# A change to a kernel

A Trainium2 kernel in raw Bass. Each change is traced through the code before it is run; then its result is given, and at the end why.

## The inputs

From the reference program:

~~~python
D_MODEL = 1024
BATCH = 1
SEQ = 256
DEPTH = 2
D_MIX = D_MODEL
HEAD_DIM = 64
RET_HEADS = 4
RET_WIDTH = RET_HEADS * HEAD_DIM
RET_CHUNK = 128
ROPE_BASE = 10000.0
NSA_HEADS = 8
NSA_KV_HEADS = 2
NSA_GROUP = NSA_HEADS // NSA_KV_HEADS
NSA_WIDTH = NSA_HEADS * HEAD_DIM
NSA_KV_WIDTH = NSA_KV_HEADS * HEAD_DIM
CMP_LEN = 32
CMP_STRIDE = 16
SEL_LEN = 64
N_SELECT = 16
WINDOW = 512
NSA_QBLOCK = 64
N_BRANCH = 3
FORCE_SCORE = 1.0e4
LRU_WIDTH = D_MIX - RET_WIDTH - NSA_WIDTH
LRU_BLOCKS = 4
LRU_BLOCK_DIM = LRU_WIDTH // LRU_BLOCKS
CONV_WIDTH = 4
LRU_C = 8.0
DEEPNORM_ALPHA = (2.0 * DEPTH) ** 0.25
DEEPNORM_BETA = (8.0 * DEPTH) ** -0.25
LN_EPS = 1e-5
IN_SIZES = (RET_WIDTH,) * 4 + (NSA_WIDTH,) + (NSA_KV_WIDTH,) * 6 + (NSA_WIDTH, NSA_HEADS * N_BRANCH, LRU_WIDTH, LRU_WIDTH)
D_IN = sum(IN_SIZES)
IN_SPLIT_POINTS = tuple(int(v) for v in np.cumsum(IN_SIZES)[:-1])
N_MIXERS = 2
DSW_GROUPS = ((128, 1), (512, 4), (2048, 16))
DSW_N_GROUPS = len(DSW_GROUPS)
def setup_inputs(seed=0):
    out = dict(first_inputs(seed))
    for name, value in second_inputs(seed + 1).items():
        if name != "x":
            out[name + "_2"] = value
    return out
def setup_inputs(seed=0):
    import zlib
    import numpy as np
    out = dict(_drawn_inputs(seed))
    spreads = {}
    factors = {'nsa_cmp_pos': 4.6,
     'lru_conv_b': 4.727,
     'lru_b_a': 8.0,
     'lru_b_x': 8.0,
     'norm_mix_2': 6.167,
     'norm_ffn_2': 3.516,
     'a_q_gain_2': 8.0,
     'a_k_gain_2': 8.0,
     'b_q_gain_2': 8.0,
     'b_k_gain_2': 8.0}
    for name, (base, spread) in spreads.items():
        noise = np.random.default_rng([zlib.crc32(name.encode()), seed]).standard_normal(out[name].shape)
        drawn = base * np.exp(spread * noise) if base else spread * noise
        out[name] = __import__('jax').numpy.asarray(drawn.astype(out[name].dtype))
    for name, factor in factors.items():
        out[name] = (out[name] * factor).astype(out[name].dtype)
    return out
~~~

## The kernel

This version passes the check below. Parts that the changes do not touch are left out, as marked.

~~~python
import math
from contextlib import ExitStack
import numpy as np
import concourse.bass as bass
from concourse import mybir
S = 256
TT = S // 128
D = 1024
KD = D // 128
HD = 64
LAYERS = 2
D_IN = 3352
# ... lines 13 to 16 left out
NEG = -1.0e30
# ... lines 18 to 23 left out
def shape_constants():
# ... lines 25 to 33 left out
    causal = np.where(c <= 128 + p, 0.0, NEG)
# ... lines 35 to 47 left out
    for kind, ok in enumerate([(dist >= 0) & (dist <= 128), (dist >= 0) & (dist % 4 == 0),
                               (dist >= 0) & (dist % 16 == 0), dist >= 0]):
        hot[bucket, kind, np.arange(384)] = 1.0
        hot[32, kind] = np.where(ok, 0.0, NEG)
    f = lambda a: np.ascontiguousarray(a, dtype=np.float32)
    return {"c_rope": f(rope), "c_decay": f(decay), "c_causal": f(causal), "c_cmp_mask": f(cmp_mask),
            "c_cmp_any": f(cmp_any), "c_head_of": f(head_of), "c_half_of": f(half_of), "c_hot": f(hot),
            "c_ident": f(np.eye(128)), "c_rep": f(rep)}
def build(nc, dram, out):
    F = mybir.dt.float32
# ... lines 58 to 104 left out
        before = sum(d["last"] for d in BLOCKS[:b])
# ... lines 106 to 126 left out
    with ctx:
        def sb(name, shape, dt=F):
            return ctx.enter_context(nc.sbuf_tensor(name, shape, dt))
        def sem(name):
            return ctx.enter_context(nc.semaphore(name))
# ... lines 132 to 138 left out
        ident = sb("ident", [128, 128])
        rope = sb("rope", [128, 2, TT, HD // 2])
        decay = sb("decay", [128, RET_HEADS, S])
        causal = sb("causal", [128, S])
# ... lines 143 to 220 left out
        ps = [ctx.enter_context(nc.psum_tensor(f"ps{i}", [128, 512], F)) for i in (0, 1)]
        ps23 = ctx.enter_context(nc.psum_tensor("ps23", [128, 1024], F))
        ps4, ps5, ps6, ps7 = [ctx.enter_context(nc.psum_tensor(f"ps{i}", [128, 512], F)) for i in (4, 5, 6, 7)]
# ... lines 224 to 226 left out
        bias_vec = nc.dram_tensor("bias_vec", [4, 16, 384], F, kind="Internal").ap()
# ... lines 228 to 231 left out
        acc_ready = sem("acc_ready")
        acc_free = [sem("acc_free0"), sem("acc_free1")]
# ... lines 234 to 311 left out
        def t_bank(ph, u, g):
            return (ps4, ps5, ps[0])[g] if ph == 2 else tr_bank[u % 2]
        def stage_plan(ph, p):
            first = p < 2
            b23 = (ps4, ps5) if first else (ps[0], ps[1])
# ... lines 317 to 334 left out
        def _(sp):
# ... lines 336 to 351 left out
        def _(pool):
# ... lines 353 to 372 left out
            pool.dma_start(ident[:, :], dram["c_ident"]).then_inc(ident_in, 16)
# ... lines 374 to 377 left out
            with nc.allow_non_contiguous_dma(reason="vectors of one element per partition"):
                pool.dma_start(hot[0:33], dram["c_hot"]).then_inc(hot_in, 16)
                pool.dma_start(relb[0:32, :], dram["rel_bias_2"]).then_inc(relb_in, 16)
                for dst, src in ((rope, "c_rope"), (decay, "c_decay"),
                                 (causal, "c_causal"), (cmp_mask, "c_cmp_mask"), (cmp_any, "c_cmp_any"),
# ... lines 383 to 432 left out
        def _(pe):
# ... lines 434 to 442 left out
            def tokens(b, half, ks):
# ... lines 444 to 446 left out
                o = ps[bank(b, half)][:, 0:n]
# ... lines 448 to 469 left out
            def features(b, j, halfway=None, before_last=None):
# ... lines 471 to 473 left out
                for f in range(4):
# ... lines 475 to 480 left out
                    o = ps[f // 2][:, (f % 2) * S:(f % 2) * S + S]
# ... lines 482 to 512 left out
            def gemms(name, count=None, halfway=None, after={}):
                for i, b in enumerate(blocks(name)[:count]):
# ... lines 515 to 533 left out
            def residual_acts(name, part):
                for t in range(TT):
                    pe.wait_ge(acc_free[t], free_count(last_block[name]) + part)
                    for i in (2 * part, 2 * part + 1):
                        for k in (0, 1):
                            mm = pe.transpose(act_bank[i][:, 128 * (2 * k + t):128 * (2 * k + t) + 128],
                                              x[:, t, 128 * (2 * i + k):128 * (2 * i + k) + 128], ident[:, :])
                        if t == TT - 1:
                            mm.then_inc(at_ps, 1)
            def normalized_acts(l, t):
                pe.wait_ge(ln_norm, TT * l + t + 1)
                for k in range(KD):
                    mm = pe.transpose(act_bank[2 * t + k // 4][:, 128 * (k % 4):128 * (k % 4) + 128],
                                      x[:, t, 128 * k:128 * k + 128], ident[:, :])
                    if k % 4 == 3:
                        mm.then_inc(at_ps, 1)
            def transpose_acts(a, src, kts, chunks=None):
                for i in range(kts // 2) if chunks is None else chunks:
                    if a == X0 and i % 2 == 0:
                        pe.wait_ge(x_in[i // 2], 16)
                    if a in (Y0, Y1):
                        pe.wait_ge(y_ready, 2 * (a == Y1) + (2 if i == 2 else 1))
                    if a in (DSW_Y, MOBA_Y):
                        pe.wait_ge(o_free, UNIT0[2 if a == DSW_Y else 3] // 4 + i + 1)
                    for q in range(4):
                        k, t = 2 * i + q // 2, q % 2
                        mm = pe.transpose(bank_of(a, i)[:, 128 * q:128 * q + 128],
                                          src[:, t, 128 * k:128 * k + 128], ident[:, :])
                    mm.then_inc(at_ps, 1)
            def retention_transposes(l):
                pe.wait_ge(rot_done, l + 1)
                for c in range(2):
                    for q in range(4):
                        p, t = q // 2, q % 2
                        mm = pe.transpose(tr_bank[c][:, 128 * q:128 * q + 128],
                                          rot[:, t, 256 * c + 128 * p:256 * c + 128 * p + 128], ident[:, :])
                    mm.then_inc(stg_ps, 1)
            def retention_scores(l, heads):
                pe.wait_ge(stg_a, STG0[l] // 2 + 4)
                pe.wait_ge(stg_d, STG0[l] // 2 + 4)
                for h in heads:
                    p, e = h // 2, 64 * (h % 2)
                    q = ret_T[e:e + 64, p, :]
                    k = ret_T[e:e + 64, 2 + p, :]
                    o = ps23[:, 512 * (h % 2):512 * (h % 2) + 384]
                    if h >= 2:
                        pe.wait_ge(rs_sb, RET_HEADS * l + h - 1)
                    pe.matmul(o[:, 0:S], k[:, 0:128], q[:, :], start=True, stop=True)
                    pe.matmul(o[:, S:384], k[:, 128:256], q[:, 128:256], start=True, stop=True).then_inc(rs_ps, 1)
            def retention_output(l):
                pe.wait_ge(cmp_o_used, l + 1)
                for h in range(RET_HEADS):
                    pe.wait_ge(rs_sb, RET_HEADS * l + h + 1)
                    v = lambda t: proj[:, t, COL["rv"] + 64 * h:COL["rv"] + 64 * h + 64]
                    o1 = ps6[:, 128 * h + 64:128 * h + 128]
                    pe.matmul(o1, ret_P[:, h, 128:256], v(0), start=True, stop=False)
                    pe.matmul(o1, ret_P[:, h, 256:384], v(1), start=False, stop=True)
                    mm = pe.matmul(ps6[:, 128 * h:128 * h + 64], ret_P[:, h, 0:128], v(0), start=True, stop=True)
                mm.then_inc(ro_ps, 1)
            def unit(ph, u, what):
                kind = ("nsa", "nsa", "dsw", "moba")[ph]
                gu = UNIT0[ph] + u
                parts = 3 if kind == "dsw" else 1
                if kind == "nsa":
                    br, h = u // 8, u % 8
                    e = 64 * (h // 4)
                    q = [nT[e:e + 64, h % 4, :]]
                    k = [nT[e:e + 64, 8 + br, :]]
                    c0 = COL[("nvs", "nvw")[br]] + e
                    v = [lambda t: proj[:, t, c0:c0 + 64]]
                    P, PT, slots = nsa_P, nsa_PT, 2
                else:
                    p, e = u // 2, 64 * (u % 2)
                    q = [stage[e:e + 64, p % 2, 2 * g, :] for g in range(parts)]
                    k = [stage[e:e + 64, p % 2, 2 * g + 1, :] for g in range(parts)]
                    if kind == "dsw":
                        v = [lambda t, g=g: qkv[:, t, 512 * (6 + g) + 64 * u:512 * (6 + g) + 64 * u + 64] for g in range(3)]
                    else:
                        v = [lambda t: qkv[:, t, 2048 + 64 * u:2048 + 64 * u + 64]]
                    P, PT, slots = big_P, big_PT, 4
                if what == "scores":
                    if kind == "dsw":
                        if u >= 1:
                            pe.wait_ge(ttr_done, gu)
                        for g in range(3):
                            pe.matmul(ps23[:, S * g:S * g + S], q[g][:, 128:256], k[g][:, :], start=True, stop=True)
                        for g in range(3):
                            mm = pe.matmul(ps7[:, 128 * g:128 * g + 128], q[g][:, 0:128], k[g][:, 0:128], start=True, stop=True)
                    else:
                        if u >= 2:
                            pe.wait_ge(ttr_done, gu - 1)
                        elif kind == "nsa":
                            pe.wait_ge(rs_sb, RET_HEADS * ph + 3 + u)
                        o = ps23[:, 512 * (u % 2):512 * (u % 2) + 384]
                        pe.matmul(o[:, 0:S], q[0][:, 128:256], k[0][:, :], start=True, stop=True)
                        mm = pe.matmul(o[:, S:384], q[0][:, 0:128], k[0][:, 0:128], start=True, stop=True)
                    mm.then_inc(s_ready, 1)
                if what == "transposes":
                    pe.wait_ge(p_ready, gu + 1)
                    for g in range(parts):
                        at = (S * g, S * g + 128, S * parts + 128 * g)
                        for i in range(3):
                            mm = pe.transpose(t_bank(ph, u, g)[:, 128 * i:128 * i + 128],
                                              P[:, u % 2, at[i]:at[i] + 128], ident[:, :])
                        mm.then_inc(t_ready, 1)
                if what == "output":
                    quad = gu // 4
                    o = ps6 if kind == "dsw" else (ps7, ps6)[quad % 2]
                    if u % 4 == 0 and kind == "dsw":
                        pe.wait_ge(o_free, quad)
                    elif u % 4 == 0 and quad >= 2:
                        pe.wait_ge(o_free, quad - 1)
                    if kind == "nsa" and u == 4:
                        pe.wait_ge(ro_used, ph + 1)
                    c = PCH0[ph] + parts * u
                    for g in range(parts):
                        engine, n = emptied_by(ph, u, g)
                        pe.wait_ge({"a": pt_a, "d": pt_d}[engine], n)
                    sl = lambda g: PT[:, (c - PCH0[ph] + g) % slots, :]
                    at = 128 * (u % 4)
                    for g in range(parts):
                        pe.matmul(o[:, at + 64:at + 128], sl(g)[:, 0:128], v[g](0), start=g == 0, stop=False)
                        pe.matmul(o[:, at + 64:at + 128], sl(g)[:, 128:256], v[g](1), start=False, stop=g == parts - 1)
                    for g in range(parts):
                        mm = pe.matmul(o[:, at:at + 64], sl(g)[:, 256:384], v[g](0), start=g == 0, stop=g == parts - 1)
                    if u % 4 == 3:
                        mm.then_inc(o_ready, 1)
            def stage_pair(ph, p):
                if p == 0:
                    pe.wait_ge(qk_norm, (6, 10)[ph - 2])
                plan = stage_plan(ph, p)
                for i, (bank, gs, c) in enumerate(plan):
                    if p < 2 and i >= 2:
                        s = STG0[ph] + len(plan) * p + i - 2
                        pe.wait_ge((stg_a, stg_d)[c], s // 2 + 1)
                    for j, g in enumerate(gs):
                        c0 = 512 * (3 * c + g) + 128 * p if ph == 2 else 1024 * c + 128 * p
                        for t in range(2):
                            at = S * j + 128 * t
                            mm = pe.transpose(bank[:, at:at + 128], qkv[:, t, c0:c0 + 128], ident[:, :])
                    mm.then_inc(stg_ps, 1)
            def staged(ph, p):
                s = STG0[ph] + len(stage_plan(ph, p)) * (p + 1)
                pe.wait_ge(stg_a, s // 2)
                pe.wait_ge(stg_d, s // 2)
            def attention_start(ph):
                unit(ph, 0, "scores")
                unit(ph, 1, "scores")
            def first_scores(ph):
                staged(ph, 0)
                unit(ph, 0, "scores")
            def second_scores(ph):
                unit(ph, 1, "scores")
                stage_pair(ph, 1)
            def attention(ph, units, hooks={}):
                pairs = units // 2 if ph >= 2 else 0
                if ph >= 2:
                    for half in range(2):
                        pe.wait_ge(acc_free[half], free_count(FIRST[("dswo", "mobao")[ph - 2]]))
                for u in range(units):
                    if pairs and u % 2 == 0 and u // 2 + 1 < pairs:
                        staged(ph, u // 2 + 1)
                    unit(ph, u, "transposes")
                    if u + 2 < units:
                        unit(ph, u + 2, "scores")
                    if pairs and u % 2 and (u + 3) // 2 < pairs:
                        if ph == 2:
                            for g in range(3):
                                engine, n = emptied_by(ph, u, g)
                                pe.wait_ge({"a": pt_a, "d": pt_d}[engine], n)
                        stage_pair(ph, (u + 3) // 2)
                    if u == units - 2 and ph != 2:
                        transpose_acts(Y_OF[ph], y, 0, (0,))
                    if u == units - 1:
                        transpose_acts(Y_OF[ph], y, 0, (1,) if ph != 2 else (0,))
                    unit(ph, u, "output")
                    if u in hooks:
                        hooks[u]()
            def nsa_transposes(l, chunks):
                s0 = STG0[l]
                before = FIRST[f"in{l}"] + (3 if chunks[-1] < 5 else 4)
                for half in range(2):
                    pe.wait_ge(acc_free[half], free_count(before))
                if l == 0:
                    pe.wait_ge(vec_sb, 1)
                for c in chunks:
                    if c == 2:
                        pe.wait_ge(k_dup_done, l + 1)
                    if c == 5:
                        pe.wait_ge(stg_d, s0 // 2 + 2)
                    for q in range(4 if c < 4 else 2):
                        i, t = q // 2, q % 2
                        if c < 2:
                            src = proj[:, t, COL["nq"] + 128 * (2 * c + i):COL["nq"] + 128 * (2 * c + i) + 128]
                        elif c < 4:
                            src = k_dup[:, c - 2, t, i, :]
                        else:
                            src = proj[:, t, COL[("nks", "nkw")[c - 4]]:COL[("nks", "nkw")[c - 4]] + 128]
                        mm = pe.transpose(nsa_bank[c][:, 128 * q:128 * q + 128], src, ident[:, :])
                    mm.then_inc(stg_ps, 1)
            def compress(l):
                pe.wait_ge(consts_in, 16 * 8)
                pe.wait_ge(cmp_blk, 2 * l + 2)
                for v in range(2):
                    for m in range(16):
                        mm = pe.matmul(ps23[0:32, 512 * v:512 * v + 64], blk[:, v, m, :], cw[:, v, m, :], start=m == 0, stop=m == 15)
                mm.then_inc(cmp_raw, 1)
            def compressed_operands(l):
                pe.wait_ge(cmp_tok, l + 1)
                pe.transpose(ps23[:, 0:32], k_c2[0:32].rearrange("p c n -> p (c n)"), ident[0:32, 0:32])
                pe.matmul(ps23[:, 512:576], rep[:, :], v_c[0:32], start=True, stop=True).then_inc(cmp_kv, 1)
            def compressed_scores(l):
                pe.wait_ge(cmp_kv_used, l + 1)
                for t in range(TT):
                    for p in range(4):
                        mm = pe.matmul(ps7[:, 128 * t + 32 * p:128 * t + 32 * p + 32],
                                       nT[:, p, 128 * t:128 * t + 128],
                                       k_bd.rearrange("p g n -> p (g n)"), start=True, stop=True)
                mm.then_inc(cmp_s, 1)
            def compressed_transposes(l):
                pe.wait_ge(cmp_p, l + 1)
                for t in range(TT):
                    mm = pe.transpose(ps4[:, 128 * t:128 * t + 128], cmp_L[:, 128 * t:128 * t + 128], ident[:, :])
                mm.then_inc(cmp_t, 1)
            def compressed_output(l):
                pe.wait_ge(cmp_pt, l + 1)
                for t in range(TT):
                    mm = pe.matmul((ps6, ps7)[t][:, :], cmp_PT[:, 128 * t:128 * t + 128],
                                   v_bd.rearrange("p h n -> p (h n)"), start=True, stop=True)
                mm.then_inc(cmp_o, 1)
            def hybrid(l):
                gemms(f"in{l}", 3)
                b = FIRST[f"in{l}"] + 4
                part(b - 1, 0)
                nsa_transposes(l, (0, 1, 2, 3, 4))
                part(b - 1, 1)
                part(b, 0)
                nsa_transposes(l, (5,))
                compress(l)
                part(b, 1)
                compressed_operands(l)
                part(b + 1, 0)
                compressed_scores(l)
                retention_transposes(l)
                part(b + 1, 1)
                retention_scores(l, (0, 1))
                compressed_transposes(l)
                part(b + 2, 0)
                compressed_output(l)
                retention_scores(l, (2, 3))
                part(b + 2, 1, before_last=lambda: attention_start(l))
                retention_output(l)
                attention(l, 16, {5: lambda: lru(l)})
            def lru(l):
                pe.wait_ge(small_in, SMALL)
                pe.wait_ge(lru_xc, 2 * l + 2)
                for half in range(2):
                    pe.wait_ge(acc_free[half], free_count(FIRST[f"out{l}"]))
                for i in range(2):
                    for c in range(2):
                        mm = pe.matmul(ps[i][:, S * c:S * c + S], gate_w[:, l, i, c, :],
# ... lines 795 to 815 left out
        def _(act):
# ... lines 817 to 831 left out
            def take(b, half):
# ... lines 833 to 840 left out
                if d["use"] == "proj":
                    dst = proj if d["name"].startswith("in") else qkv
                    if dst is proj and d["c0"] == COL["nq"]:
                        act.activation(dst[:, half, d["c0"]:d["c0"] + n].rearrange("p (j g d) -> p g j d", j=4, g=2),
                                       ps[at].rearrange("p (g j d) -> p g j d", j=4, g=2), ACT.Copy).then_inc(acc_free[at], 1)
                    else:
                        act.activation(dst[:, half, d["c0"]:d["c0"] + n], ps[at][:, 0:n], ACT.Copy,
                                       scale=1.0 if dst is proj else rstd[:, 0, half:half + 1]).then_inc(acc_free[at], 1)
                if d["use"] == "qk":
# ... lines 850 to 852 left out
                    act.activation(qkv[:, half, d["c0"]:d["c0"] + n], ps[at][:, :], ACT.Copy)
                    act.activation(sq[i % 2][:, half, :], ps[at][:, :], ACT.Square).then_inc(acc_free[at], 1)
                if d["use"] == "lru":
                    act.activation(lru_T[:, 2 * half:2 * half + 2, :].rearrange("p c n -> p (c n)"), ps[at][:, :], ACT.Copy).then_inc(acc_free[at], 1)
                if d["use"] == "relu2":
# ... lines 858 to 861 left out
                    act.activation(y[:, 0, 512 * (g % 2):512 * (g % 2) + 512], ps[at][:, :], ACT.Relu).then_inc(acc_free[at], 1)
# ... lines 863 to 895 left out
            def gemms(name, count=None, begin=None, also={}):
                for i, b in enumerate(blocks(name)[:count]):
# ... lines 898 to 946 left out
            def units(ph, n, hooks={}, start=None):
                kind = ("nsa", "nsa", "dsw", "moba")[ph]
                parts = 3 if kind == "dsw" else 1
                P, PT, slots = (nsa_P, nsa_PT, 2) if kind == "nsa" else (big_P, big_PT, 4)
# ... lines 951 to 1005 left out
            def hybrid(l):
# ... lines 1007 to 1033 left out
                units(l, 16, start="both")
# ... lines 1035 to 1038 left out
                units(l, 16, {5: lambda: splits(b + 2, 1), 6: lambda: [lru_gates(l, i) for i in range(3)], 8: lambda: lru_decay(l),
                              10: lambda: lru_root(l), 13: lambda: lru_operand(l)})
            def lru_gates(l, step):
                if step < 2:
                    act.wait_ge(lru_z, l + 1)
                    for c in range(2):
                        act.activation(lru_w[:, 1 + step, c, :], ps[step][:, S * c:S * c + S], ACT.Tanh,
# ... lines 1046 to 1087 left out
            gemms("dsw", begin=lambda: square_sums(0), also={(7, 0): lambda: units(2, DSW_HEADS, start="stage"), (7, 1): lambda: units(2, DSW_HEADS, start="first"),
                                                             (8, 0): lambda: units(2, DSW_HEADS, start="second")})
            units(2, DSW_HEADS)
# ... lines 1091 to 1094 left out
            gemms("moba", also={(0, 0): lambda: residual_rest(MOBA_U, 1, 2), (4, 1): lambda: units(3, MOBA_HEADS, start="stage"),
                                (5, 0): lambda: units(3, MOBA_HEADS, start="first"), (5, 1): lambda: units(3, MOBA_HEADS, start="second")})
            units(3, MOBA_HEADS)
# ... lines 1098 to 1102 left out
        def _(dve):
# ... lines 1104 to 1127 left out
            def take(b, half):
# ... lines 1129 to 1133 left out
                if d["use"] in ("deepnorm", "residual"):
                    dve.wait_ge(acc_ready, ready(b, half))
                    r = x[:, half, d["c0"]:d["c0"] + n]
                    if d["use"] == "deepnorm":
                        dve.scalar_tensor_tensor(out=r, in0=r, scalar=ALPHA, in1=ps[at][:, 0:n],
                                                 op0=ALU.mult, op1=ALU.add).then_inc(acc_free[at], 1)
                    else:
                        w = rstd[:, 1, half:half + 1] if d["name"].startswith("down") else 1.0
                        dve.scalar_tensor_tensor(out=r, in0=ps[at][:, 0:n], scalar=w, in1=r,
# ... lines 1143 to 1199 left out
            def gemms(name, count=None, begin=None, also={}):
                for i, b in enumerate(blocks(name)[:count]):
# ... lines 1202 to 1259 left out
            def units(ph, n, hooks={}, start=None):
                kind = ("nsa", "nsa", "dsw", "moba")[ph]
                parts = 3 if kind == "dsw" else 1
                P, PT, slots = (nsa_P, nsa_PT, 2) if kind == "nsa" else (big_P, big_PT, 4)
# ... lines 1264 to 1272 left out
                def logits(u):
# ... lines 1274 to 1277 left out
                    if kind == "nsa":
                        m1, m0 = causal[:, :], causal[:, 128:256]
                    else:
                        bu = u + (DSW_HEADS if kind == "moba" else 0)
# ... lines 1282 to 1284 left out
                    if kind == "dsw":
                        s1, s0 = ps23[:, 0:w1].rearrange("p (g n) -> p g n", g=3), ps7[:, 0:384].rearrange("p (g n) -> p g n", g=3)
                        o0 = P[:, u % 2, w1:w1 + 384].rearrange("p (g n) -> p g n", g=3)
                    else:
                        s1, s0 = [ps23[:, 512 * (u % 2) + a:512 * (u % 2) + b] for a, b in ((0, S), (S, 384))]
                        o0 = P[:, u % 2, S:384]
                        if kind == "moba":
                            m1, m0 = spread(bias_T[:, bu % 2, 255:256], [(-1, S)]), spread(bias_T[:, bu % 2, 127:128], [(-1, 128)])
                    o1 = P[:, u % 2, 0:w1]
                    if kind == "dsw":
# ... lines 1295 to 1304 left out
                def quad_output(u0):
# ... lines 1306 to 1309 left out
                    o = (ps6 if kind == "dsw" else (ps7, ps6)[quad % 2]).rearrange("p (h d) -> p h d", d=HD)
                    if kind == "nsa":
# ... lines 1312 to 1442 left out
            def hybrid(l):
# ... lines 1444 to 1471 left out
                units(l, 16, start="both")
# ... lines 1473 to 1477 left out
                units(l, 16, {0: norm[0], 1: norm[1], 2: lambda: lru_conv(l, 0), 3: lambda: lru_conv(l, 1), 4: norm[2],
# ... lines 1479 to 1493 left out
            def lru_gate(l):
                (xc, th_r, *_), (xf, _, ti, _, _, _, tg) = lru_views()
# ... lines 1496 to 1501 left out
            def lru_square(l):
                _, (_, _, _, af, tf, rf, _) = lru_views()
# ... lines 1504 to 1506 left out
            def lru_scan(l, c):
                (_, _, _, a, t, res, _), (_, _, ti, _, tf, rf, tg) = lru_views()
# ... lines 1509 to 1514 left out
            def lru_operand(l):
                _, (_, _, _, _, _, rf, _) = lru_views()
# ... lines 1517 to 1576 left out
            gemms("dsw", begin=lambda: rms(0), also={(7, 0): lambda: units(2, DSW_HEADS, start="stage"), (7, 1): lambda: units(2, DSW_HEADS, start="first"),
                                                     (8, 0): lambda: units(2, DSW_HEADS, start="second")})
            units(2, DSW_HEADS)
# ... lines 1580 to 1583 left out
            gemms("moba", also={(0, 0): lambda: residual_rest(MOBA_U, 1, 2), (4, 1): lambda: units(3, MOBA_HEADS, start="stage"),
                                (5, 0): lambda: units(3, MOBA_HEADS, start="first"), (5, 1): lambda: units(3, MOBA_HEADS, start="second")})
            units(3, MOBA_HEADS)
# ... lines 1587 to 1590 left out
def kernel(**inputs):
# ... lines 1592 to 1595 left out
    for name, a in [(n, inputs[n]) for n in PARAMS] + list(shape_constants().items()):
        a = np.ascontiguousarray(a)
        arrays[f"in_{name}"] = a
        dram[name] = nc.dram_tensor(f"in_{name}", a.shape, mybir.dt.from_np(a.dtype), kind="ExternalInput").ap()
    out = nc.dram_tensor("out_0", (1, S, D), mybir.dt.float32, kind="ExternalOutput").ap()
# ... lines 1601 to 1603 left out
~~~

## The check

Each version is built for the chip and then run in the instruction-level simulator with its race detector on. The run must end, and the outputs must be finite and agree with the reference within bounds. A version can fail by a data race, a semaphore race, a deadlock, NaN or inf, wrong values, a read of memory that it has not written, or a refusal by the build. The simulator fills memory that was never written with NaN and refuses most reads of bytes that still belong to an earlier tile.

## Change 1, to the kernel above

~~~diff
--- before.py
+++ after.py
@@ -685,6 +685,9 @@
             def second_scores(ph):
                 unit(ph, 1, "scores")
                 stage_pair(ph, 1)
+            def filler(count):
+                for _ in range(count):
+                    pe.matmul(ps[0][:, 0:S], ident[:, :], causal[:, :], start=True, stop=True)
             def attention(ph, units, hooks={}):
                 pairs = units // 2 if ph >= 2 else 0
                 if ph >= 2:
@@ -693,6 +696,7 @@
                 for u in range(units):
                     if pairs and u % 2 == 0 and u // 2 + 1 < pairs:
                         staged(ph, u // 2 + 1)
+                    filler((1, 1, 0, 1)[ph])
                     unit(ph, u, "transposes")
                     if u + 2 < units:
                         unit(ph, u + 2, "scores")
@@ -706,6 +710,8 @@
                         transpose_acts(Y_OF[ph], y, 0, (0,))
                     if u == units - 1:
                         transpose_acts(Y_OF[ph], y, 0, (1,) if ph != 2 else (0,))
+                    if u < units - 2:
+                        filler((1, 1, 0, 1)[ph])
                     unit(ph, u, "output")
                     if u in hooks:
                         hooks[u]()
~~~

### Trace

**Step 1. The hunks.**
- Hunk 1 defines `filler(count)`: PE matmuls into `ps[0][:, 0:S]`, reading `ident` and `causal`, with no wait and no increment.
- Hunk 2 calls it before `unit(ph, u, "transposes")`: one matmul for ph 0, 1 and 3, none for ph 2.
- Hunk 3 calls it before `unit(ph, u, "output")` when `u < units - 2`, with the same counts. In the 16-unit hybrid loop that is u = 0..13.

**Step 2. Operand legality.** The stationary operand `ident` is [128,128] and the moving operand `causal` is [128,256], both fp32 in SBUF. The output is 256 fp32 columns, 1 KiB, inside one 2 KiB bank, and PE may write PSUM. The shapes agree. Is `-1e30` a danger? Products with zero are zero and the diagonal gives -1e30, so the result stays finite. No build refusal appears.

**Step 3. Is `causal` loaded before PE reads it?** It arrives by the Pool queue's DMA. In `hybrid(l)` PE runs `compress(l)` before `attention`, with `pe.wait_ge(consts_in, 16 * 8)`. The increment on the causal DMA itself is in left-out lines, so this wait can be credited only probably. `ident` has been used by PE many times before. This is not the main concern.

**Step 4. Semaphores.** `filler` neither waits nor increments. Every count keeps its value, so no new deadlock or semaphore race follows. By the same token, nothing protects the new write except waits already present on PE before it.

**Step 5. Who else uses ps[0] in the hybrid attention?** The call is `attention(l, 16, {5: lambda: lru(l)})`. The printed part of `lru(l)` waits `acc_free[half]` up to `free_count(FIRST[f"out{l}"])` for both halves, then writes `ps[i][:, S * c:S * c + S]` for i = 0, 1 and c = 0, 1. With i = 0, c = 0 that is `ps[0][:, 0:256]`, exactly the filler's bytes. ACT reads them in `lru_gates(l, step)`: `act.wait_ge(lru_z, l + 1)`, then `ACT.Tanh` from `ps[step][:, S * c:S * c + S]`; step 0 reads ps[0].

**Step 6. Trips around u = 5 and 6, layer 0.**
- PE, u = 5: filler, transposes, scores of unit 7, filler, output of unit 5, then hook `lru(0)`, which writes the gate sums into ps[0] and ps[1].
- PE, u = 6: the first statement that issues anything is `filler(1)`. `pairs` is 0 for ph 0, so `staged` is skipped. The wait `pe.wait_ge(p_ready, gu + 1)` lies inside `unit(..., "transposes")`, after the filler.
- ACT calls `lru_gates` from hook 6 of its own `units` loop, after waiting `lru_z` >= 1.

Does any wait put the filler after ACT's Tanh? Between the last gate matmul and the filler nothing waits on ACT, and the semaphore of the gate matmuls orders only gate write before ACT read. The filler's write is therefore unordered with the Tanh read of `ps[0][:, 0:256]`. Matmuls complete in program order, so the overwrite in practice comes right behind the gate sums: z for c = 0 becomes causal values, and a wrong tanh follows. It is also a PE write beside an ACT read in the same bank and quadrants, which the Trainium skill's PSUM page describes as a collision that hardware does not arbitrate.

**Step 7. The first trip, u = 0.** Before `attention`, `part(b + 2, 0)` and `part(b + 2, 1, ...)` fill the accumulators, which `take` reads from `ps[at]` and then increments `acc_free[at]`. For ph < 2 `attention` does not wait on `acc_free`; the first such wait in this stretch is in `lru`, at hook 5. Which of the two banks those reads of `take` use is left out (`bank`), yet a u = 0 filler into ps[0] has no printed wait behind the last block's readers. A second race is likely here, earlier than step 6.

**Step 8. Phase 3.** For p >= 2 `stage_plan` gives `b23 = (ps[0], ps[1])`. At u = 1, `stage_pair(3, 2)` writes staging transposes for other engines to drain under `stg_ps`, and `filler` before `output` at that same u then writes ps[0] with no wait on `stg_a` or `stg_d`. The wait in `staged(3, 2)` comes only at u = 2. The exact plan is left out, but the pattern is the same. Phase 2 has count 0 and is untouched.

**Step 9. Weighing.** The certain fault is the unordered PE write against ACT's read of the LRU gates in ps[0], with possible earlier ones at u = 0. Wrong values would follow too, but the race detector meets the conflict during the run, before outputs are compared. The forecast is a data race on PSUM bank ps[0].

Verdict before the run: it fails with a data race (chance of passing: 2 in 100).

### Result

The version failed with a data race.

~~~text
PsumBankConflict: PSUM bank conflict (core 0): PE WRITE(ps0) and the earlier Activation READ(ps0) both use PSUM bank 0, partitions 0-31, and nothing orders them: the earlier instruction is Activation instruction #49 and engine PE is only synchronized with Activation instructions through #47.
Prior Instruction I-6495 : ACT Activation wait:S[acc_ready]>=13 out=[dt.float32@area_set+16432:[[19008, 128], [1, 512]]] in=[dt.float32@ps0_set:[[512, 128], [1, 512]], 0, 1, 0] func=ActivationFunctionType.Copy  update:S[acc_free0]++1
Current Instruction I-1048 :  PE Matmult out=[dt.float32@ps0_set:[[512, 128], [1, 256]]] in=[dt.float32@causal_set:[[256, 128], [1, 256]], dt.float32@ident_set:[[128, 128], [1, 128]]] start_tensor_calc=True stop_tensor_calc=True tile_size=(128, 128) tile_position=(0, 0) 
~~~

## Trying a fix

Step 7 found it: PE's filler Matmult writes `ps0` and nothing orders it after the read by Activation's Copy, instruction #49, which increments `acc_free0`; PE is synchronized only through #47. Steps 6 and 8 give the same slip. Each filler needs a bank already drained for PE: the transpose banks.

~~~diff
--- before.py
+++ after.py
@@ -686,7 +686,7 @@
                 unit(ph, 1, "scores")
                 stage_pair(ph, 1)
-            def filler(count):
-                for _ in range(count):
-                    pe.matmul(ps[0][:, 0:S], ident[:, :], causal[:, :], start=True, stop=True)
+            def filler(ph, u):
+                for _ in range((1, 1, 0, 1)[ph]):
+                    pe.matmul(t_bank(ph, u, 0)[:, 0:S], ident[:, :], causal[:, :], start=True, stop=True)
             def attention(ph, units, hooks={}):
                 pairs = units // 2 if ph >= 2 else 0
@@ -697,5 +697,5 @@
                     if pairs and u % 2 == 0 and u // 2 + 1 < pairs:
                         staged(ph, u // 2 + 1)
-                    filler((1, 1, 0, 1)[ph])
+                    filler(ph, u)
                     unit(ph, u, "transposes")
                     if u + 2 < units:
@@ -712,5 +712,5 @@
                         transpose_acts(Y_OF[ph], y, 0, (1,) if ph != 2 else (0,))
                     if u < units - 2:
-                        filler((1, 1, 0, 1)[ph])
+                        filler(ph, u + 1)
                     unit(ph, u, "output")
                     if u in hooks:
~~~

Both fillers now write columns that the next transposes into that bank overwrite. `output` of unit u - 2 or u - 1 has already waited on `pt_a` or `pt_d` for that bank's last reader. Before unit 0, `retention_scores`, `compressed_output` and, in phase 3, `staged` likely drain both banks. The remaining risks are the left-out `tr_bank`, `bank_of` and `stage_plan` choices, and whether `consts_in` covers `causal`. No count changes, so a pass is likely. Chance of passing: 85 in 100.

The patched version passed the check.

The pass confirms for the simulator that the fillers in the banks of `t_bank` race with nothing; that no value of theirs is read follows from the code, where the next transposes into the bank overwrite the same columns. It was not run on a chip. The patch cures the fault and keeps every filler, its count and its place, before `transposes` or before `output`. Which banks `tr_bank` holds is left out, and so are the ends of the pairs of steps 6 and 8, so the cause's "give the same slip" is a guess there.

## Why change 1 failed

The deciding rule is in the message and on the Trainium skill's PSUM page: accesses by two engines to one bank and quadrant must be ordered. Before the change no filler existed: for ph 0 `attention` waits on no `acc_free`, and `lru(l)` waits for it before it reuses the banks. On a chip, overlap raises PSUM_COLLISION, and an early write destroys columns not yet copied; the failing version was not run there.

The trace in hindsight. The forecast was right. Step 7 decided it: "a u = 0 filler into ps[0] has no printed wait behind the last block's readers". Step 9 ranked wrongly: "The certain fault is the unordered PE write against ACT's read of the LRU gates"; the fault met first is the accumulator `Copy`, which step 9 called only "possible". Step 6's claim that nothing waits on ACT rests partly on the left-out end of `lru`; that pair and step 8's staging pair were not reached. In the patched version the fillers go to the banks of `t_bank`, likely neither of those pairs' banks. Step 3's doubt is settled for the simulator: the patched version also reads `causal` on PE after `compress`. Steps 7 and 8 leaned on unseen `bank` and plan lines.

To carry over. When dummy PE matmuls are added to keep the array busy, check that their PSUM bank has no undrained reader at any trip, the first included, by finding the wait PE passes for that bank's last reader. For a dummy matmul over all 128 rows, as here, a bank whose last reads and writes by other engines PE has already waited for, where no accumulation group is open, and whose same bytes a real PE write overwrites before another engine touches the bank, is a safe place.
